# A change to a kernel

A Trainium2 kernel in Tile. Each change is traced through the code before it is run; then its result is given, and at the end why.

## The inputs

From the reference program:

~~~python
D_MODEL = 1024
BATCH = 1
SEQ = 256
DEPTH = 2
DEC_BATCH = 8
DEC_SEQ = 16
PAST_LEN = 512
CHUNK = 64
N_A_LAYERS = DEPTH // 2
N_B_LAYERS = DEPTH - N_A_LAYERS
SSM_EXPAND = 2
SSM_INNER = SSM_EXPAND * D_MODEL
SSM_HEAD_DIM = 64
SSM_HEADS = SSM_INNER // SSM_HEAD_DIM
SSM_STATE = 128
SSM_GROUPS = 8
SSM_HEADS_PER_GROUP = SSM_HEADS // SSM_GROUPS
CONV_WIDTH = 4
CONV_DIM = SSM_INNER + 2 * SSM_GROUPS * SSM_STATE
SSM_IN_DIM = SSM_INNER + CONV_DIM + SSM_HEADS
WINDOW = 128
WIN_CHUNKS = WINDOW // CHUNK
ATTN_HEADS = 16
KV_HEADS = 4
ATTN_HEAD_DIM = 64
Q_PER_KV = ATTN_HEADS // KV_HEADS
KV_DIM = KV_HEADS * ATTN_HEAD_DIM
PEER_HEADS = 8
PEER_NKEYS = 128
PEER_EXPERTS = PEER_NKEYS * PEER_NKEYS
PEER_QDIM = 256
PEER_HALF = PEER_QDIM // 2
PEER_TOPK = 16
PEER_TOKEN_BLOCK = 128
EPS = 1e-6
kernel_name = 'yoco_ssd_swa_sink_peer_stream_step'
~~~

The reference program's inputs, by name, type and shape:

~~~text
x_prompt: float32 [1, 256, 1024]
x_sample: float32 [8, 16, 1024]
state_ssm: float32 [1, 8, 32, 64, 128]
state_conv: float32 [1, 8, 3, 4096]
cache_k_win: float32 [8, 128, 4, 64]
cache_v_win: float32 [8, 128, 4, 64]
norm_mix: float32 [2, 1024]
norm_ffn: float32 [2, 1024]
norm_kv: float32 [1024]
norm_final: float32 [1024]
m_w_in: float32 [1, 1024, 6176]
m_conv_w: float32 [1, 4, 4096]
m_conv_b: float32 [1, 4096]
m_dt_bias: float32 [1, 32]
m_a_log: float32 [1, 32]
m_d_skip: float32 [1, 32]
m_norm: float32 [1, 2048]
m_w_out: float32 [1, 2048, 1024]
a_w_kv: float32 [1024, 512]
a_b_kv: float32 [512]
a_w_q: float32 [1, 1024, 1024]
a_b_q: float32 [1, 1024]
a_sinks: float32 [1, 16]
a_w_o: float32 [1, 1024, 1024]
a_b_o: float32 [1, 1024]
p_w_q: float32 [2, 1024, 2048]
p_sub_k1: float32 [2, 128, 128]
p_sub_k2: float32 [2, 128, 128]
p_u: float32 [2, 16384, 1024]
p_v: float32 [2, 16384, 1024]
~~~

## The kernel

This version passes the check below. Parts that the changes do not touch are left out, as marked.

~~~python
from contextlib import ExitStack, contextmanager
from itertools import chain
import concourse.bass as bass
import concourse.tile as tile
from concourse import mybir
from concourse.masks import make_identity
from concourse._compat import with_exitstack
F32 = mybir.dt.float32
F32R = mybir.dt.float32r
I32 = mybir.dt.int32
U32 = mybir.dt.uint32
BF16 = mybir.dt.bfloat16
F16 = mybir.dt.float16
AF = mybir.ActivationFunctionType
OP = mybir.AluOpType
AX = mybir.AxisListType
P = 128
D = 1024
KD = D // P
NB = 3
NP = 256
NT = NB * P
NSEQ = 8
HELD = (mybir.EngineType.PE, mybir.EngineType.DVE, mybir.EngineType.Activation)
TS = 16
# ... lines 26 to 29 left out
PH = 8
TOPK = 16
NKEY = 128
NEG = -1.0e30
# ... lines 34 to 58 left out
V_DUE = [82, 85, 90, 96, 103, 148, 156, 162, 167, 173, 178, 183, 188, 193, 199, 211,
# ... lines 60 to 62 left out
def encoder_step(ctx: ExitStack, tc: tile.TileContext, t_in, t_out):
# ... lines 64 to 66 left out
    def T(pl, shape, dt=F32, tag=None, bufs=None):
        n_names[0] += 1
        return pl.tile(shape, dt, tag=tag, name=f"{tag}_{n_names[0]}", **({} if bufs is None else {"bufs": bufs}))
    const = ctx.enter_context(tc.tile_pool(name="const", bufs=1))
# ... lines 71 to 74 left out
    pin = tc.keep_in_program_order
    @contextmanager
    def in_order(engines=HELD):
        traced = nc.cur_bb.bb.instructions
        n, last = len(traced), {}
        for i in traced:
            last[i.engine] = i
        kind = mybir.DependencyInfo(mybir.DependencyClass.NoSync, mybir.DependencyReason.DATA)
        yield
        for i in traced[n:]:
            if i.engine in engines:
                if i.engine in last:
                    tc.add_manual_dep(i, last[i.engine].name, kind, reason="in order")
                last[i.engine] = i
    def bank(shape):
        return T(psum, shape, F32, tag="bank", bufs=8)
# ... lines 91 to 94 left out
    ident = T(const, [P, P], F32, tag="ident")
    make_identity(nc, ident)
    ioh = T(const, [P, P], F16, tag="ioh")
    with tc.tile_pool(name="iota", bufs=1, side="right") as iota:
# ... lines 99 to 103 left out
    gcol = T(const, [P, 5, KD], F32, tag="gcol")
    sync.dma_start(gcol, t_in["g_cols"])
    same_q = T(const, [P, GR], F32, tag="same_q")
    T(const, [P, 24], F32, tag="fill")
    dve.tensor_reduce(same_q, ident.rearrange("p (q i) -> p q i", i=TG), axis=AX.X, op=OP.add)
    last_lo = [None]
    def split(hi, lo, raw, scale=None):
        hi32 = hi.bitcast(F32)
        if scale is None:
            act.copy(hi, raw)
            dve.tensor_tensor(lo, raw, hi32, op=OP.subtract)
        else:
            act.activation(hi, raw, AF.Copy, scale=scale)
            last_lo[0] = dve.scalar_tensor_tensor(lo, raw, scale, hi32, op0=OP.mult, op1=OP.subtract)
        return hi, lo
    more, turn_of = {}, {}
    def ring(n, dt, tag, bufs):
        if n == D and tag in more:
            pl, extra = more[tag]
            turn_of[tag] = (turn_of.get(tag, -1) + 1) % (bufs + extra)
            if turn_of[tag] >= bufs:
                return T(pl, [P, n], dt, tag=tag + "x", bufs=extra)
        return T(stream, [P, n], dt, tag=tag, bufs=bufs)
    def load_raw(src, n=D):
        raw = ring(n, F32, "raw", 4)
        sync.dma_start(raw, src)
        return raw
    def load_split(src, n=D):
        return split_raw(load_raw(src, n), n)
    def split_raw(raw, n=D):
        hi = ring(n, F32R, "hi", 2)
        lo = ring(n, F32R, "lo", 2)
        return split(hi, lo, raw)
    def gemm_cols(ps, wt, xhi, xlo, c0, c1):
        whi, wlo = wt
        for k in range(KD):
            s = slice(k * P, (k + 1) * P)
            pe.matmul(ps, whi[:, s], xhi[:, k, c0:c1], start=(k == 0), stop=False)
            pe.matmul(ps, whi[:, s], xlo[:, k, c0:c1], start=False, stop=False)
            pe.matmul(ps, wlo[:, s], xhi[:, k, c0:c1], start=False, stop=(k == KD - 1))
    def gemm_rows(accs, terms, first, last):
        for b, halves in enumerate(accs):
            n = halves[0].shape[-1]
            m = len(halves)
            for part in ([[hf] for hf in range(m)] if last else [range(m)]):
                for i, ((whi, wlo), xhi, xlo) in enumerate(terms):
                    st, sp = first and i == 0, last and i == len(terms) - 1
                    for x, w, s_, e_ in ((xhi(b), whi, st, False), (xhi(b), wlo, False, False), (xlo(b), whi, False, sp)):
                        for hf in part:
                            mm = pe.matmul(halves[hf], x, w[:, hf * n:(hf + 1) * n], start=s_, stop=e_)
                            if len(terms) > 1:
                                pin(mm)
    def gemm_row_loop(accs, terms):
        held, n = [], 0
        for term, more in terms:
# ... lines 159 to 162 left out
    class Norm:
# ... lines 164 to 168 left out
        def square(self, b, hf, out=None):
            act.activation(bank([P, 512]) if out is None else out, self.h[:, b, hf * 512:hf * 512 + 512], AF.Square,
                           scale=1.0 / 32, accum_out=self.s2[:, b, hf:hf + 1])
# ... lines 172 to 175 left out
        def scale(self, b, out, parts=1):
# ... lines 177 to 181 left out
        T(pl, [P, 56], F32, tag="fill")
    def open_h():
        hold["pool"] = tc.tile_pool(name="resid", bufs=1, side="right")
# ... lines 185 to 190 left out
    def mamba(h_src):
        with ExitStack() as c:
# ... lines 193 to 207 left out
            with tc.tile_pool(name="mxn", bufs=1) as xn_pool:
                xn = T(xn_pool, [P, NB, D], F32, tag="xn")
                nrm = Norm(h)
# ... lines 211 to 227 left out
            two = c.enter_context(tc.tile_pool(name="m2", bufs=2))
# ... lines 229 to 261 left out
            if True:
                def steps():
# ... lines 264 to 319 left out
                    pt = bank([P, P])
# ... lines 321 to 334 left out
                class Conv:
# ... lines 336 to 341 left out
                    def evict(self, ps):
# ... lines 343 to 348 left out
                        act.activation(self.cv[:, :CVW], xp[:, 0:CVW], AF.Identity, scale=convw[:, ci, 0:1],
                                       bias=convb[:, ci:ci + 1])
# ... lines 351 to 368 left out
                class Group:
# ... lines 370 to 485 left out
                    def fade_outer(self):
                        self.yo = T(two, [P, 2, 256], F32, tag="yo", bufs=1)
# ... lines 488 to 490 left out
                    def outputs(self, last=False):
                        if last:
# ... lines 493 to 500 left out
                    def add_outer(self):
                        for j in range(2):
                            for b in (1, 2):
                                pe.matmul(self.pY[j][:, b * P:(b + 1) * P], self.yo[:, b - 1, j * P:(j + 1) * P], ident,
                                          start=False, stop=(b == 2))
                    def gated(self, j):
                        if j == 0:
                            self.y = T(two, [P, 2, NT], F32, tag="y", bufs=1)
# ... lines 509 to 523 left out
                    def turn(self):
                        for j in range(2):
                            ct = 2 * self.g + j
                            split(yhi[:, ct], ylo[:, ct], self.y[:, j], scale=ng[:, ct:ct + 1])
# ... lines 528 to 532 left out
                    def s0_products(self, qs):
                        self.pss = {q: bank([P, 2, 256]) for q in qs}
                        for w in range(2):
                            for q in qs:
                                rows = slice(32 * q, 32 * q + 32)
                                pin(pe.matmul(self.pss[q][:, w], self.Bt[rows, 2 + w], self.xde[rows, 2],
                                              start=True, stop=True, tile_position=(32 * q, 0)))
                    def s0_sum(self):
                        for q, ps in self.pss.items():
# ... lines 542 to 556 left out
                next(st_)
# ... lines 558 to 560 left out
                next(st_, None)
# ... lines 562 to 583 left out
                for nm in ("k", "v"):
                    pin(pool.dma_start(t_out["sm_" + nm][:, 0:P - TS, :], t_in["cache_" + nm][:, TS:P, :]))
                raws = [load_raw(source(*tiles[i])) for i in range(2)]
                gs[2].fetch_ab()
                wt = split_raw(raws.pop(0))
                pend = None
                with in_order(HELD + (mybir.EngineType.Pool,)):
                    for i, (g, k) in enumerate(tiles):
                        c, p, nx = gs[g], gs[g - 1], gs[g + 1] if g + 1 < GROUPS else None
                        ps = bank([P, NT])
                        whi, wlo = wt
                        for kk in range(KD):
                            w = whi[:, kk * P:(kk + 1) * P]
                            pe.matmul(ps, w, xhi[:, kk], start=(kk == 0), stop=False)
                            pe.matmul(ps, w, xlo[:, kk], start=False, stop=False)
                        raws.append(load_raw(source(*tiles[i + 2]) if i + 2 < len(tiles)
# ... lines 600 to 602 left out
                        elif k == "x1" and nx:
                            nx.fetch_ab()
                        nhi, nlo = ring(D, F32R, "hi", 2), ring(D, F32R, "lo", 2)
                        raw = raws.pop(0)
                        act.copy(nhi, raw)
                        if pend and pend[0]:
                            pend[0].evict(pend[2])
                        elif pend:
# ... lines 611 to 616 left out
                        for kk in range(KD):
                            pe.matmul(ps, wlo[:, kk * P:(kk + 1) * P], xhi[:, kk], start=False, stop=(kk == KD - 1))
# ... lines 619 to 621 left out
                        dve.tensor_tensor(nlo, raw, nhi.bitcast(F32), op=OP.subtract)
# ... lines 623 to 627 left out
                        elif k == "c":
                            p.s0_fade()
                        elif k == "x0":
                            for j in range(2):
                                p.gated(j)
                        elif k == "x1":
# ... lines 634 to 636 left out
                        elif k == "z0":
                            p.s0_sum()
                        elif k == "z1":
# ... lines 640 to 647 left out
                        elif k == "x0":
                            c.spread()
                        elif k == "z1":
                            c.b_keep()
                        if k == "b":
                            c.BT = out = T(two, [P, NT], F32, tag="BT")
                        elif k == "c":
                            c.CT = out = T(two, [P, NT], F32, tag="CT")
                        elif k == "x0":
                            c.xs = T(two, [P, 2, NT], F32, tag="xs", bufs=1)
                        elif k == "z0":
                            c.zs = T(two, [P, 2, NT], F32, tag="zs", bufs=1)
                        if k[0] == "x":
                            out = c.xs[:, int(k[1])]
                        elif k[0] == "z":
# ... lines 663 to 669 left out
                        elif k == "c":
                            p.add_outer()
                        elif k == "x1":
                            p.s0_products(range(4))
                        elif k == "z0":
                            c.pairs()
                            c.b_turn()
                        else:
                            for b in range(NB):
                                c.x_turn(b)
                    act.activation(pend[1], pend[2], AF.Silu)
                    for b in range(NB):
                        gs[-1].x_scale(b)
                ready = [wt, split_raw(raws.pop(0))]
                last = gs[-1]
                accs = [[bank([P, 512]) for _ in range(2)] for _ in range(NB)]
                psq = []
                def out_terms():
                    for ct in range(16):
                        if ct == 2:
                            last.states()
                            last.outputs(True)
                        elif ct == 4:
                            last.finish()
                        elif ct == 5:
                            last.turn()
                        elif ct == 7:
                            last.carry(2)
                        elif ct == 9:
                            psq.append(bank([P, NB]))
                            for b in range(NB):
                                pe.matmul(psq[0][:, b:b + 1], ssq[:, b * P:(b + 1) * P], ones1[:, 0:1], start=True, stop=True)
                            last.store()
                            sync.dma_start(t_out["convs"], cst)
                        yield (ready[ct] if ct < 2 else load_split(t_in["w_out"][ct * P:(ct + 1) * P, :]),
                               lambda b, ct=ct: yhi[:, ct, b * P:(b + 1) * P],
                               lambda b, ct=ct: ylo[:, ct, b * P:(b + 1) * P]), 15 - ct
                gemm_row_loop(accs, out_terms())
                ry = T(small, [P, NB], F32, tag="ry")
                dve.tensor_scalar(ry, psq[0], 1.0 / INNER, EPS, op0=OP.mult, op1=OP.add)
                rs = T(small, [P, NB], F32, tag="rs")
                pool.tensor_tensor(rs, ry, mhalf, op=OP.pow)
                def add(b, hf):
                    hh = h[:, b, hf * 512:(hf + 1) * 512]
                    dve.scalar_tensor_tensor(hh, accs[b][hf], rs[:, b:b + 1], hh, op0=OP.mult, op1=OP.add)
                hold["add"] = add
    def attention():
        with ExitStack() as c:
            one = c.enter_context(tc.tile_pool(name="a1", bufs=1))
            two = c.enter_context(tc.tile_pool(name="a2", bufs=2))
            T(two, [P, 32], F32, tag="fill", bufs=1)
            h = hold["h"]
            bq = T(one, [P, 8], F32, tag="bq")
            bkv = T(one, [P, 512], F32, tag="bkv")
            snk = T(one, [P, 16], F32, tag="snk")
            nsnk = T(one, [P, 16], F32, tag="nsnk")
            snks = T(one, [P, 2], F32, tag="snks")
            nsnks = T(one, [P, 2], F32, tag="nsnks")
            T(one, [P, 8], F32, tag="fill")
            ck = T(one, [64, NSEQ, 4, P], F32, tag="ck")
            cv = T(one, [P, NSEQ, 256], F32, tag="cv")
            bo = T(one, [P, D], F32, tag="bo")
            def constants():
                def row(t, src):
                    pin(pool.dma_start(t, bass.AP(tensor=src.tensor, offset=src.offset, ap=[[0, P], [1, t.shape[-1]]])))
                pin(pool.dma_start(bq, t_in["b_q"]))
                row(bkv, t_in["b_kv"])
                row(snk, t_in["sinks"])
                pin(pool.dma_start(snks, t_in["sinks_s"]))
                pin(pool.dma_start(ck, t_in["ckT"]))
# ... lines 740 to 754 stand in the diff
                    pool.memset(maskS[:, s, P + s * TS:P + (s + 1) * TS], 0.0)
            oT = T(c.enter_context(tc.tile_pool(name="ao", bufs=1)), [P, 8, NT], F32, tag="oT")
            one = c.enter_context(tc.tile_pool(name="a4", bufs=1))
            qT = T(one, [P, 8, NT], F32, tag="qT")
            kv = T(one, [P, NB, 512], F32, tag="kv")
            qs = T(one, [64, NSEQ, 4, 4, TS], F32, tag="qs")
            kT = T(one, [P, 4, NT], F32, tag="kT")
            xpool = c.enter_context(tc.tile_pool(name="ax", bufs=1))
            kctx = tc.tile_pool(name="akx", bufs=1)
            kpool = kctx.__enter__()
            xn = oT.rearrange("p c t -> p (c t)").rearrange("p (b d) -> p b d", d=D)
            ends, nrm = hold.pop("end")
# ... lines 767 to 772 stand in the diff
                    if k not in turned:
                        turned[k] = bank([P, NT])
                    for b in bs:
                        pe.transpose(turned[k][:, b * P:(b + 1) * P], xn[:, b, k * P:(k + 1) * P], ident)
            with in_order():
# ... lines 778 to 901 stand in the diff
                        dve.tensor_copy(pT, pt)
                    else:
                        act.copy(pT, pt)
                    PT[u].append(pT)
            def values(u):
                kind, i, n = u
                pT = PT.pop(u)
                if kind == "p":
                    po = bank([P, 2, P])
                    nkb = (1, 2)[i]
# ... lines 912 to 919 stand in the diff
                    for s in range(2):
                        for h2 in range(2):
                            vs = slice((2 * n + h2) * 64, (2 * n + h2) * 64 + 64)
                            for kb in range(2):
                                v = cv[:, 2 * i + s, vs] if kb == 0 else kv[:, 2, 256 + vs.start:256 + vs.stop]
# ... lines 925 to 932 stand in the diff
            todo = []
            for n in range(4):
# ... lines 935 to 979 stand in the diff
            hold["add"] = add
    def peer(l):
        with ExitStack() as c:
            one = c.enter_context(tc.tile_pool(name="p1", bufs=1))
            eidU = T(one, [P, GR, TG], I32, tag="eidU")
            gU = T(one, [P, TG], F32, tag="gU")
            cU = T(one, [P, TG], F32, tag="cU")
            e1T = T(one, [P, NP, 2], F16, tag="e1T")
            e2T = T(one, [P, NP, 2], F16, tag="e2T")
            g2 = T(one, [P, NP, 2, 2], F16, tag="g2")
            gT = T(one, [P, P], F32, tag="gT")
            eidT = T(one, [P, P], I32, tag="eidT")
            HE = NKEY // 2
            gpools = [c.enter_context(tc.tile_pool(name="pg0", bufs=1))]
            G = [T(gpools[0], [P, HE, NP], F32, tag="G0"), None]
            qp0 = tc.tile_pool(name="pq0", bufs=1)
            qpool0 = qp0.__enter__()
            qp = tc.tile_pool(name="pq", bufs=1)
            qpool = qp.__enter__()
            gap = lambda n, i: T(qpool, [P, n // 4], F32, tag=f"gap{i}")
            sk = T(qpool0, [P, 2, P], F32, tag="sk")
            sync.dma_start(sk, t_in["sub_k"][l])
            qTp = T(qpool0, [P, 2 * PH, NP], F32, tag="qTp")
            gap(192, 0)
            qhi = T(qpool, [P, KD, NT], F32R, tag="qhi")
            qlo = T(qpool, [P, KD, NT], F32R, tag="qlo")
            gap(64, 1)
            grow = G[0][:, HE - 4:].rearrange("p e t -> p (e t)")
            src = t_in["ffn_rows"][l]
            sync.dma_start(grow, bass.AP(tensor=src.tensor, offset=src.offset, ap=[[0, P], [1, D]]))
            h = hold["h"]
            add = hold.pop("add")
            xn = [qTp[:, 4 * b:4 * b + 4].rearrange("p c t -> p (c t)") for b in range(NB)]
            lent = tc.tile_pool(name="pe0", bufs=1)
            lpool = lent.__enter__()
            more.update(hi=(lpool, 1), lo=(lpool, 1))
            turn_of.update(hi=1, lo=1)
            raws = [load_raw(t_in["p_w_q"][l, ct]) for ct in range(2)]
            nrm = Norm(h)
            def sums(b, hf):
                add(b, hf)
                nrm.square(b, hf, xn[b][:, hf * 512:hf * 512 + 512])
            turned = {}
            def turn(ks, bs):
                for k in ks:
                    if k not in turned:
                        turned[k] = bank([P, NT])
                    for b in bs:
                        pe.transpose(turned[k][:, b * P:(b + 1) * P], xn[b][:, k * P:(k + 1) * P], ident)
            spill = T(dram, [P, NB, D], F32, tag=f"hd{l}")
            with in_order():
                wq = [split_raw(raws[0])]
                sums(0, 0)
                sums(0, 1)
                sums(1, 0)
                nrm.rstd(0)
                nrm.scale(0, xn[0])
                sums(1, 1)
                sums(2, 0)
                nrm.rstd(1)
                sums(2, 1)
                nrm.scale(1, xn[1])
                nrm.rstd(2)
                nrm.scale(2, xn[2], 2)
                for b in range(2):
                    turn(range(6), [b])
# ... lines 1046 to 1048 left out
            xfctx = tc.tile_pool(name="pxf", bufs=1, side="right")
            xfpool = xfctx.__enter__()
            xf = T(xfpool, [P, KD, NP], F32, tag="xf")
            fill(xfpool)
            def exact(k):
                act.activation(xf[:, k], turned[k][:, :NP], AF.Copy, scale=gcol[:, 2 + l, k:k + 1])
            def ready(k):
                return split(qhi[:, k], qlo[:, k], turned[k], scale=gcol[:, 2 + l, k:k + 1])
            with in_order():
                turn(range(6), [2])
                ahead = [bank([P, NT]) for _ in range(2)]
                hi1 = ring(D, F32R, "hi", 2)
                lo1 = ring(D, F32R, "lo", 2)
                act.copy(hi1, raws[1])
                for k in range(KD):
# ... lines 1064 to 1067 left out
                    pe.matmul(ahead[0], wq[0][0][:, ks], qhi[:, k], start=(k == 0), stop=False)
                    pe.matmul(ahead[1], hi1[:, ks], qhi[:, k], start=(k == 0), stop=False)
                    pe.matmul(ahead[0], wq[0][0][:, ks], qlo[:, k], start=False, stop=False)
                    pe.matmul(ahead[1], hi1[:, ks], qlo[:, k], start=False, stop=False)
                    pe.matmul(ahead[0], wq[0][1][:, ks], qhi[:, k], start=False, stop=(k == KD - 1))
                    if k in (1, 2):
                        turn([k + 5], range(NB))
                for k in range(2, KD):
                    exact(k)
                dve.tensor_tensor(lo1, raws[1], hi1.bitcast(F32), op=OP.subtract)
                for k in range(KD):
                    pe.matmul(ahead[1], lo1[:, k * P:(k + 1) * P], qhi[:, k], start=False, stop=(k == KD - 1))
                wq.append(load_split(t_in["p_w_q"][l, 2]))
# ... lines 1081 to 1094 left out
            VS, CI, IX, ES = {}, {}, {}, {}
# ... lines 1096 to 1099 left out
            def top16(vals, idx, src):
                tmp = T(qpool, list(src.shape), F32, tag=f"tk{src.shape[-1]}", bufs=2)
# ... lines 1102 to 1106 left out
            def route(b, hd, q1, q2):
# ... lines 1108 to 1116 left out
                for i in range(2):
                    top16(v[:, i], IX[b][:, i, hd], ps[:, i])
                    yield
                cand = T(qpool, [P, NCAND], F32, tag="cand", bufs=2)
                for c0, i0, i1, n in ((0, 0, 2, 16), (32, 2, 8, 8), (80, 8, 16, 1)):
                    m = i1 - i0
                    dve.tensor_tensor(cand[:, c0:c0 + m * n].rearrange("p (a b) -> p a b", b=n),
# ... lines 1124 to 1126 left out
                yield
            def decode(b, hs):
# ... lines 1129 to 1144 left out
                dve.tensor_tensor(ij[:, 1], p, m, op=OP.subtract)
                yield
# ... lines 1147 to 1153 left out
                yield
# ... lines 1155 to 1157 left out
                yield
# ... lines 1159 to 1163 left out
                yield
            def group(tok, g):
                return tok.rearrange("p (c g r) -> p g c r", c=4, g=GR)[:, g]
            def route_end(b):
                vs = VS[b]
                g = T(qpool, [P, PH, TOPK], F32, tag="gate", bufs=1)
                dve.tensor_tensor(g, vs, vs[:, :, 0:1].to_broadcast([P, PH, TOPK]), op=OP.subtract)
                act.activation(g, g, AF.Exp)
                den = T(qpool, [P, PH], F32, tag="gden", bufs=1)
                dve.tensor_reduce(den, g, axis=AX.X, op=OP.add)
                dve.reciprocal(den, den)
                dve.tensor_tensor(g, g, den.unsqueeze(2).to_broadcast([P, PH, TOPK]), op=OP.mult)
                es = [ES[b][:, 0], ES[b][:, 1]]
                if b == 2:
                    dve.tensor_scalar(es[0], es[0], float(NKEY), float(l * NKEY * NKEY), op0=OP.mult, op1=OP.add)
                    dve.tensor_tensor(es[0], es[0], es[1], op=OP.add)
                for _ in range(DELAY[b == 2]):
                    yield
                rest = gT if b == 2 else T(qpool, [P, P], F32, tag="gcols")
                srcs = [(g, rest)]
                srcs += ([(es[0], eidT)] if b == 2 else
                         [(es[0], e1T[:, b * P:(b + 1) * P]), (es[1], e2T[:, b * P:(b + 1) * P])])
                ps = bank([P, 3, P])
                for i, (s_, d_) in enumerate(srcs):
                    pin(pe.transpose(ps[:, i], s_.rearrange("p h k -> p (h k)"), ident))
                for i, (s_, d_) in enumerate(srcs):
                    twice = len(d_.shape) == 3
                    dve.tensor_copy(d_, ps[:, i].unsqueeze(2).to_broadcast([P, P, 2]) if twice else ps[:, i])
                if b == 2:
# ... lines 1193 to 1197 left out
                    for _ in range(DELAY[1]):
                        yield
                    pu = bank([P, GR + 1, TG])
                    for g_ in range(GR + 1):
                        for q in range(GR):
                            pin(pe.matmul(pu[:, g_], lay[:, g_], ident[:, q * TG:(q + 1) * TG],
# ... lines 1204 to 1206 left out
                yield
                if b < 2:
                    bs = slice(b * P, (b + 1) * P)
                    dve.tensor_scalar(g2[:, bs, 0], rest.unsqueeze(2).to_broadcast([P, P, 2]), GSCALE, None, op0=OP.mult)
                    dve.scalar_tensor_tensor(rest, rest, GSCALE, g2[:, bs, 0, 0], op0=OP.mult, op1=OP.subtract)
                    dve.tensor_copy(g2[:, bs, 1], rest.unsqueeze(2).to_broadcast([P, P, 2]))
            def routing(b, query):
                for hd in range(PH):
                    while query(hd) is None:
                        yield
                    yield from route(b, hd, *query(hd))
                    if hd % 4 == 3:
                        yield from decode(b, slice(hd - 3, hd + 1))
                yield from route_end(b)
            def pull(gen, n):
                for _ in range(n):
                    if next(gen, gen) is gen:
                        return False
                return True
            qs = []
            sample = routing(2, lambda hd: qs[2 * hd:2 * hd + 2] if len(qs) > 2 * hd + 1 else None)
            def prompt_query(b):
                return lambda hd: ([qTp[:, 2 * hd + i, b * P:(b + 1) * P] for i in range(2)]
                                   if len(qs) > 2 * hd + 1 else None)
            prompt = chain(routing(0, prompt_query(0)), routing(1, prompt_query(1)))
            for ct in range(2 * PH):
                if ct < 2:
                    ps = ahead[ct]
                else:
                    ps = bank([P, NT])
                    gemm_cols(ps, wq[1] if ct == 2 else load_split(t_in["p_w_q"][l, ct]), qhi, qlo, 0, NT)
                qs.append(T(qpool, [P, P], F32, tag="qs", bufs=4))
                act.copy(qs[ct], ps[:, NP:])
                act.copy(qTp[:, ct], ps[:, :NP])
                pull(sample, 2)
                if ct >= EARLY[0]:
# ... lines 1243 to 1245 left out
            def gather(tile_, tab, idx):
                pool.indirect_dma_start(out=tile_, out_offset=None, in_=tab,
                                        in_offset=bass.IndirectOffsetOnAxis(ap=idx, axis=0))
                return tile_
            def fetch_u(k):
                if k < P:
                    g, j = divmod(k, TG)
                    extra = k % 4 == 3 and k >= more.get("u", P)
                    tile_ = T(lpool, [P, D], F32, tag="gathx", bufs=1) if extra else T(one, [P, D], F32, tag="gath", bufs=3)
                    urows[k] = gather(tile_, t_in["p_u"], eidU[:, g, j:j + 1])
            def fetch_v(n, s):
                half, e = slot = tuple(v_slot(n, s))
                taken[slot] = 2 * NKEY + HE
                room[0] -= 1
                tile_ = G[half][:, e:e + 4].rearrange("p e t -> p (e t)")
# ... lines 1261 to 1278 left out
            def u_item(k):
# ... lines 1280 to 1284 left out
                tile_ = urows.pop(k)
# ... lines 1286 to 1400 left out
            accs, tail = [], []
# ... lines 1402 to 1456 left out
            def quads(s):
# ... lines 1458 to 1460 left out
                first = 4 * sum(d < 2 * HE for d in V_DUE)
# ... lines 1462 to 1500 left out
            gpools.append(c.enter_context(tc.tile_pool(name="pg1", bufs=1)))
# ... lines 1502 to 1513 left out
            for e2 in range(HE):
                if mult:
                    w_mult(*mult.pop())
                nxt = u_weights(HE + e2 + 1) if e2 < HE - 1 else v_weights(0)
# ... lines 1518 to 1535 left out
            lpool = (lent := tc.tile_pool(name="pe1", bufs=1, side="right")).__enter__()
# ... lines 1537 to 1542 left out
            for e2 in range(2 * HE):
# ... lines 1544 to 1564 left out
                if e2 == AHEAD - 1:
# ... lines 1566 to 1568 left out
                    nrm = Norm(h)
# ... lines 1570 to 1577 left out
    def final():
        with tc.tile_pool(name="f0", bufs=1) as low, tc.tile_pool(name="f1", bufs=1) as one:
# ... lines 1580 to 1582 left out
            ends, nrm = hold.pop("end")
# ... lines 1584 to 1679 left out
    t_in = {k: nc.dram_tensor(f"in_{k}", v.shape, _mybir.dt.from_np(v.dtype), kind="ExternalInput").ap()
            for k, v in arrays.items()}
# ... lines 1682 to 1686 left out
~~~

## The check

Each version is built for the chip and then run in the instruction-level simulator with its race detector on. The run must end, and the outputs must be finite and agree with the reference within bounds. A version can fail by a data race, a semaphore race, a deadlock, NaN or inf, wrong values, a read of memory that it has not written, or a refusal by the build. The simulator fills memory that was never written with NaN and refuses most reads of bytes that still belong to an earlier tile. Tile gives a tile its slot at its first write; tiles of one tag take their slots in the order in which the code first writes them, while other ready work may be reordered; a deadlock over slots is found when the kernel is built.

## Change 1, to the kernel above

~~~diff
--- before.py
+++ after.py
@@ -740,15 +740,8 @@
                 pin(pool.dma_start(cv, t_in["cache_v"].rearrange("s k d -> k s d")))
                 row(bo, t_in["b_o"])
             idb = T(one, [P, P], BF16, tag="idb")
-            mask0 = T(one, [P, 2, P], BF16, tag="mask0")
-            mask1 = T(one, [P, 2, NP], BF16, tag="mask1")
             maskS = T(one, [P, NSEQ, NP], BF16, tag="maskS")
             def masked():
-                pool.memset(mask0, 0.0)
-                pool.memset(mask0[0:64, :, 64:128], NEG)
-                pool.memset(mask1, 0.0)
-                pool.memset(mask1[0:64, :, 192:256], NEG)
-                pool.memset(mask1[64:128, :, 0:64], NEG)
                 pool.memset(maskS[:, :, 0:P], 0.0)
                 pool.memset(maskS[:, :, P:], NEG)
                 for s in range(NSEQ):
@@ -767,6 +760,17 @@
             khi, klo = [T(kpool, [P, KD, NT], F32R, tag="xhi0"), T(kpool, [P, KD, NT], F32R, tag="xlo0")]
             qhi, qlo = [T(xpool, [P, KD, NT], F32R, tag="xhi1"), T(xpool, [P, KD, NT], F32R, tag="xlo1")]
             kw = {0: load_raw(t_in["w_kv"][0:P, :], 512)}
+            stream_of = [t_in["w_q"][ct] for ct in range(8)] + [t_in["w_o"][ct * P:(ct + 1) * P, :]
+                                                               for ct in (0, 1, 2, 3, 0, 1, 2, 3, 4, 5, 6, 7)]
+            ahead_, wts = [], []
+            def load_ahead(n):
+                while stream_of and len(ahead_) < n:
+                    ahead_.append(load_raw(stream_of.pop(0)))
+            def step_weights():
+                load_ahead(2)
+                if ahead_:
+                    wts.append(split_raw(ahead_.pop(0)))
+                    load_ahead(2)
             turned = {}
             def turn(ks, bs):
                 for k in ks:
@@ -778,124 +782,159 @@
                 nrm.scale(2, xn[:, 2])
                 nrm.rstd(0)
                 ends(1, 0)
-                hi0 = ring(512, F32R, "hi", 2)
-                lo0 = ring(512, F32R, "lo", 2)
-                act.copy(hi0, kw[0])
                 ends(1, 1)
                 nrm.scale(0, xn[:, 0])
                 nrm.rstd(1)
-                dve.tensor_tensor(lo0, kw[0], hi0.bitcast(F32), op=OP.subtract)
                 nrm.scale(1, xn[:, 1], 2)
+                hi0 = ring(512, F32R, "hi", 2)
+                lo0 = ring(512, F32R, "lo", 2)
+                split(hi0, lo0, kw[0])
                 for b, n in ((2, 3), (0, 2), (1, 1)):
                     for _ in range(n):
                         turn(range(5), [b])
                 wt = hi0, lo0
                 accs = [[bank([P, 512])] for _ in range(NB)]
+                def kv_part(k):
+                    return split(khi[:, k], klo[:, k], turned[k], scale=gcol[:, 4, k:k + 1])
+                def q_part(k):
+                    return split(qhi[:, k], qlo[:, k], turned[k], scale=gcol[:, 1, k:k + 1])
+                kv_part(0)
                 for k in range(KD):
-                    split(khi[:, k], klo[:, k], turned[k], scale=gcol[:, 4, k:k + 1])
-                    nxt = load_split(t_in["w_kv"][(k + 1) * P:(k + 2) * P, :], 512) if k < KD - 1 else None
                     if k:
-                        split(qhi[:, k - 1], qlo[:, k - 1], turned[k - 1], scale=gcol[:, 1, k - 1:k])
+                        q_part(k - 1)
+                    if k < KD - 1:
+                        nxt = load_split(t_in["w_kv"][(k + 1) * P:(k + 2) * P, :], 512)
+                        kv_part(k + 1)
+                    else:
+                        q_part(k)
+                        step_weights()
                     gemm_rows(accs, [(wt, lambda b: khi[:, k, b * P:(b + 1) * P], lambda b: klo[:, k, b * P:(b + 1) * P])],
                               k == 0, k == KD - 1)
                     wt = nxt
                     if 1 <= k < 4:
                         turn([k + 4], DONE)
-                split(qhi[:, KD - 1], qlo[:, KD - 1], turned[KD - 1], scale=gcol[:, 1, KD - 1:KD])
+                def q_tile(ct):
+                    whi, wlo = wts.pop(0)
+                    ps = bank([P, NT])
+                    for k in range(KD):
+                        w = whi[:, k * P:(k + 1) * P]
+                        pe.matmul(ps, w, qhi[:, k], start=(k == 0), stop=False)
+                        pe.matmul(ps, w, qlo[:, k], start=False, stop=False)
+                    yield
+                    for k in range(KD):
+                        pe.matmul(ps, wlo[:, k * P:(k + 1) * P], qhi[:, k], start=False, stop=(k == KD - 1))
+                    q_out.append((ct, ps))
+                    yield
+                def q_evict():
+                    while q_out:
+                        ct, ps = q_out.pop(0)
+                        act.activation(qT[:, ct], ps, AF.Identity, bias=bq[:, ct:ct + 1])
+                        n, g2 = divmod(ct, 2)
+                        for half in range(2):
+                            dve.tensor_copy(qs[:, :, n, 2 * g2 + half],
+                                            qT[64 * half:64 * half + 64, ct, NP:].rearrange("p (s t) -> p s t", t=TS))
+                def k_turn(n):
+                    ps = bank([P, NT])
+                    for r2 in range(2):
+                        for b in range(NB):
+                            pe.matmul(ps[64 * r2:64 * r2 + 64, b * P:(b + 1) * P], kv[:, b, n * 64:(n + 1) * 64], ident,
+                                      start=True, stop=True)
+                    return ps
+                with tc.issue_after(nrm.last.ins):
+                    masked()
+                    constants()
+                q_out = []
+                for _ in q_tile(0):
+                    pass
+                for b in range(NB):
+                    dve.tensor_tensor(kv[:, b], accs[b][0], bkv, op=OP.add)
+                step_weights()
                 dve.tensor_copy(idb, ident)
-            with tc.issue_after(nrm.last.ins):
-                masked()
-                constants()
+                dve.tensor_scalar(nsnk, snk, -1.0, None, op0=OP.mult)
+                dve.tensor_scalar(nsnks, snks, -1.0, None, op0=OP.mult)
+                q_evict()
+                pk = k_turn(0)
+                act.copy(kT[:, 0], pk)
+                for _ in q_tile(1):
+                    pass
+                step_weights()
+                q_evict()
+                for n in range(1, 4):
+                    pk = k_turn(n)
+                    act.copy(kT[:, n], pk)
             kctx.__exit__(None, None, None)
-            def q_tile(ct):
-                ps = bank([P, NT])
-                gemm_cols(ps, load_split(t_in["w_q"][ct]), qhi, qlo, 0, NT)
-                act.activation(qT[:, ct], ps, AF.Identity, bias=bq[:, ct:ct + 1])
-                n, g2 = divmod(ct, 2)
-                for half in range(2):
-                    dve.tensor_copy(qs[:, :, n, 2 * g2 + half],
-                                    qT[64 * half:64 * half + 64, ct, NP:].rearrange("p (s t) -> p s t", t=TS))
-            q_tile(0)
-            q_tile(1)
-            for b in range(NB):
-                dve.tensor_tensor(kv[:, b], accs[b][0], bkv, op=OP.add)
-            dve.tensor_scalar(nsnk, snk, -1.0, None, op0=OP.mult)
-            dve.tensor_scalar(nsnks, snks, -1.0, None, op0=OP.mult)
-            for n in range(4):
-                ps = bank([P, NT])
-                for r2 in range(2):
-                    for b in range(NB):
-                        pe.matmul(ps[64 * r2:64 * r2 + 64, b * P:(b + 1) * P], kv[:, b, n * 64:(n + 1) * 64], ident,
-                                  start=True, stop=True)
-                act.copy(kT[:, n], ps)
             pool.dma_start(t_out["pr_k"], kv[:, 1, 0:256])
             pool.dma_start(t_out["pr_v"], kv[:, 1, 256:512])
             for i, nm in enumerate(("k", "v")):
                 for s in range(NSEQ):
                     pool.dma_start(t_out["sm_" + nm][s, P - TS:P, :],
                                    kv[s * TS:(s + 1) * TS, 2, i * 256:(i + 1) * 256])
-            P_, PT, SC = {}, {}, {}
-            LAG = 2
-            def masks(u):
+            SM, PT, live = {}, {}, {}
+            def scores(u):
                 kind, i, n = u
                 if kind == "p":
-                    m = (mask0, mask1)[i]
-                    SC[u] = [bank(m.shape) for _ in range(2)]
-                else:
-                    m = maskS[:, 2 * i:2 * i + 2]
-                    SC[u] = [bank([P, 2, NP])]
-                for ps in SC[u]:
-                    pin(pe.matmul(ps, idb, m, start=True, stop=False))
-            def scores(u):
-                kind, i, n = u
-                pss = SC.pop(u)
-                if kind == "p":
                     nk = (P, NP)[i]
+                    pss = [bank([P, 2, nk]) for _ in range(2)]
                     for j in range(2):
                         for par in range(2):
                             hf = slice(64 * par, 64 * par + 64)
-                            pin(pe.matmul(pss[par][:, j], qT[hf, 2 * n + j, i * P:(i + 1) * P], kT[hf, n, 0:nk],
-                                          start=False, stop=(j == 1)))
+                            pe.matmul(pss[par][:, j], qT[hf, 2 * n + j, i * P:(i + 1) * P], kT[hf, n, 0:nk],
+                                      start=True, stop=True)
                     sink, nsink = (t[:, 4 * n:4 * n + 4].rearrange("p (j r) -> p r j", r=2) for t in (snk, nsnk))
                 else:
                     nk = NP
+                    pss = [bank([P, 2, NP])]
+                    pe.matmul(pss[0], idb, maskS[:, 2 * i:2 * i + 2], start=True, stop=False)
                     for s in range(2):
                         for part in range(2):
                             for h2 in range(2):
                                 lhs = qs[:, 2 * i + s, 2 * n + h2].rearrange("p g t -> p (g t)")
                                 k_ = kT[0:64, 2 * n + h2, NP:] if part else ck[:, 2 * i + s, 2 * n + h2]
-                                pin(pe.matmul(pss[0][64 * h2:64 * h2 + 64, s, part * P:part * P + P], lhs, k_,
-                                              start=False, stop=(s + part == 2)))
+                                pe.matmul(pss[0][64 * h2:64 * h2 + 64, s, part * P:part * P + P], lhs, k_,
+                                          start=False, stop=(s + part == 2))
                     sink, nsink = (t[:, n:n + 1].unsqueeze(2).to_broadcast([P, 1, 2]) for t in (snks, nsnks))
+                live[u] = pss, nk, sink, nsink
+            def largest(u):
+                kind, i, n = u
+                pss, nk, sink, nsink = live[u]
                 m = len(pss)
                 nm, es, den = [T(two, [P, 2, 2], F32, tag=nm_, bufs=4)[:, :m] for nm_ in ("nm", "es", "den")]
                 for q, ps in enumerate(pss):
+                    if kind == "p":
+                        dve.memset(ps[0:64, :, nk - 64:nk], NEG)
+                        if i:
+                            dve.memset(ps[64:128, :, 0:64], NEG)
                     dve.tensor_reduce(nm[:, q], ps, axis=AX.X, op=OP.max)
                 dve.scalar_tensor_tensor(nm, nm, -0.125, nsink, op0=OP.mult, op1=OP.min)
                 dve.tensor_tensor(es, sink, nm, op=OP.add)
-                act.activation(es, es, AF.Exp)
+                live[u] = pss, nk, nm, es, den
+            def exps(u):
+                pss, nk, nm, es, den = live[u]
                 sms = []
                 for q, ps in enumerate(pss):
-                    sm = T(two, [P, 512], F32, tag="sm", bufs=2 * (LAG + 2))[:, :2 * nk].rearrange(
-                        "p (n k) -> p n k", k=nk)
+                    sm = T(two, [P, 512], F32, tag="sm", bufs=8)[:, :2 * nk].rearrange("p (n k) -> p n k", k=nk)
                     for j in range(2):
                         act.activation(sm[:, j], ps[:, j], AF.Exp, bias=nm[:, q, j:j + 1], scale=0.125,
                                        accum_out=den[:, q, j:j + 1])
                     sms.append(sm)
+                act.activation(es, es, AF.Exp)
+                live[u] = sms, es, den
+            def shares(u):
+                sms, es, den = live.pop(u)
                 dve.tensor_tensor(den, den, es, op=OP.add)
                 dve.reciprocal(den, den)
                 for q, sm in enumerate(sms):
                     for j in range(2):
                         dve.tensor_scalar(sm[:, j], sm[:, j], den[:, q, j:j + 1], None, op0=OP.mult)
-                P_[u] = sms
+                SM[u] = sms
             def transposes(u):
                 PT[u] = []
-                for q, sm in enumerate(P_.pop(u)):
+                for q, sm in enumerate(SM.pop(u)):
                     nkb = sm.shape[2] // P
                     pt = bank([P, 2, nkb, P])
                     for j in range(2):
                         for kb in range(nkb):
-                            pin(pe.transpose(pt[:, j, kb], sm[:, j, kb * P:(kb + 1) * P], ident))
+                            pe.transpose(pt[:, j, kb], sm[:, j, kb * P:(kb + 1) * P], ident)
                     pT = T(two, [P, 512], F32, tag="pT", bufs=4)[:, :2 * nkb * P].rearrange(
                         "p (n k q) -> p n k q", k=nkb, q=P)
                     if q or u[0] == "s":
@@ -912,8 +951,8 @@
                     for j in range(2):
                         for kb in range(nkb):
                             for h2 in range(2):
-                                pin(pe.matmul(po[64 * h2:64 * h2 + 64, j], kv[:, kb, 256 + n * 64:256 + (n + 1) * 64],
-                                              pT[h2][:, j, kb], start=(kb == 0), stop=(kb == nkb - 1)))
+                                pe.matmul(po[64 * h2:64 * h2 + 64, j], kv[:, kb, 256 + n * 64:256 + (n + 1) * 64],
+                                          pT[h2][:, j, kb], start=(kb == 0), stop=(kb == nkb - 1))
                     act.copy(oT[:, 2 * n:2 * n + 2, i * P:(i + 1) * P], po)
                 else:
                     po = bank([P, 2, 2, 2, TS])
@@ -925,8 +964,7 @@
                                 for g2 in range(2):
                                     rhs = pT[0][:, s, kb, 64 * h2:64 * h2 + 64].rearrange(
                                         "p (a b t) -> p b a t", b=2, t=TS)[:, g2]
-                                    pin(pe.matmul(po[64 * g2:64 * g2 + 64, s, h2], v, rhs, start=(kb == 0),
-                                                  stop=(kb == 1)))
+                                    pe.matmul(po[64 * g2:64 * g2 + 64, s, h2], v, rhs, start=(kb == 0), stop=(kb == 1))
                     for s in range(2):
                         t0 = NP + (2 * i + s) * TS
                         act.copy(oT[:, 4 * n:4 * n + 4, t0:t0 + TS], po[:, s].rearrange("p n a t -> p (n a) t"))
@@ -935,45 +973,68 @@
                 todo += [("p", b, n) for b in range(2)]
                 if n % 2:
                     todo += [("s", s, n // 2) for s in range(NSEQ // 2)]
+            N = len(todo)
             q_at = {0: 2, 1: 3, 3: 4, 5: 5, 7: 6, 8: 7}
+            o_at = {N - 4: [0], N - 3: [1], N - 2: [2], N - 1: [3], N: [0, 1], N + 1: [2], N + 2: [3]}
             late = c.enter_context(tc.tile_pool(name="a3", bufs=1))
             ohi = T(late, [P, 8, NT], F32R, tag="ohi")
             olo = T(late, [P, 8, NT], F32R, tag="olo")
+            extra = c.enter_context(tc.tile_pool(name="a5", bufs=1))
+            more.update(hi=(extra, 1), lo=(extra, 1))
+            turn_of.update(hi=1, lo=1)
             accs = []
-            def out_split(ct):
-                split(ohi[:, ct], olo[:, ct], oT[:, ct])
-            def out_term(ct):
-                return (load_split(t_in["w_o"][ct * P:(ct + 1) * P, :]),
-                        lambda b: ohi[:, ct, b * P:(b + 1) * P], lambda b: olo[:, ct, b * P:(b + 1) * P])
-            first = len(todo) - 4
-            for i in range(len(todo) + LAG + 1):
-                if i in (5, 6, 7):
-                    pin(dve.tensor_tensor(h[:, i - 5], h[:, i - 5], bo, op=OP.add))
-                if i < len(todo):
-                    masks(todo[i])
-                if 0 <= i - LAG < len(todo):
-                    transposes(todo[i - LAG])
-                if i < len(todo):
-                    scores(todo[i])
-                if 0 <= i - LAG - 1 < len(todo):
-                    values(todo[i - LAG - 1])
-                if i in q_at:
-                    q_tile(q_at[i])
-                if i == first - 1:
-                    accs += [[bank([P, 512]) for _ in range(2)] for _ in range(2)]
-                if 0 <= i - first < 4:
-                    ct = i - first
-                    out_split(ct)
-                    gemm_rows(accs, [out_term(ct)], ct == 0, False)
-            accs.append([bank([P, 512]) for _ in range(2)])
-            for ct in range(4, 8):
-                out_split(ct)
-            shift = lambda term: (term[0], lambda b: term[1](b + 2), lambda b: term[2](b + 2))
-            for ct in range(4):
-                gemm_rows(accs[2:], [shift(out_term(ct))], ct == 0, False)
-            gemm_rows(accs, [out_term(4)], False, False)
-            gemm_rows(accs, [out_term(5)], False, False)
-            gemm_rows(accs, [out_term(6), out_term(7)], False, True)
+            def out_split(ct, c0=0, c1=NT):
+                split(ohi[:, ct, c0:c1], olo[:, ct, c0:c1], oT[:, ct, c0:c1])
+            def out_term(ct, b0=0):
+                return (wts.pop(0), lambda b: ohi[:, ct, (b0 + b) * P:(b0 + b + 1) * P],
+                        lambda b: olo[:, ct, (b0 + b) * P:(b0 + b + 1) * P])
+            with in_order():
+                for i in range(N + 3):
+                    q_evict()
+                    if 0 <= i - 1 < N:
+                        shares(todo[i - 1])
+                    if 0 <= i - 2 < N:
+                        transposes(todo[i - 2])
+                    if i < N:
+                        scores(todo[i])
+                    if i in q_at:
+                        tile_ = q_tile(q_at[i])
+                        next(tile_)
+                    if i < N:
+                        largest(todo[i])
+                    if i == N - 4:
+                        accs += [[bank([P, 512]) for _ in range(2)] for _ in range(2)]
+                    if i == N:
+                        accs.append([bank([P, 512]) for _ in range(2)])
+                    if i < N:
+                        exps(todo[i])
+                    for ct in o_at.get(i, ())[:1]:
+                        lo_ = i >= N
+                        gemm_rows(accs[2:] if lo_ else accs[:2], [out_term(ct, 2 * lo_)], ct == 0, False)
+                        step_weights()
+                    if 0 <= i - 3 < N:
+                        values(todo[i - 3])
+                    for ct in o_at.get(i, ())[1:]:
+                        gemm_rows(accs[2:], [out_term(ct, 2)], False, False)
+                        step_weights()
+                    if i in q_at:
+                        next(tile_)
+                        step_weights()
+                    if i in (5, 6, 7):
+                        dve.tensor_tensor(h[:, i - 5], h[:, i - 5], bo, op=OP.add)
+                    if N - 5 <= i < N - 1:
+                        out_split(i - (N - 5))
+                    elif N - 1 <= i < N + 1:
+                        for ct in (4, 5) if i == N - 1 else (6, 7):
+                            out_split(ct, 0, NP)
+                for ct in range(4, 8):
+                    out_split(ct, NP, NT)
+                step_weights()
+                for ct in (4, 5):
+                    gemm_rows(accs, [out_term(ct)], False, False)
+                    step_weights()
+                gemm_rows(accs, [out_term(6), out_term(7)], False, True)
+                more.clear()
             def add(b, hf):
                 hh = h[:, b, hf * 512:(hf + 1) * 512]
                 dve.tensor_tensor(hh, hh, accs[b][hf], op=OP.add)
~~~

### Trace

1. The hunks in order.
- Masks: mask0 and mask1 (512 + 1024 B) and their Pool memsets go; maskS stays.
- New `stream_of`, `ahead_`, `wts`, `load_ahead`, `step_weights`: tags raw, hi, lo.
- K/V block: the hi0/lo0 split moves later, and splits run one k ahead. `q_tile` becomes a two-part generator. Constants, kv add, q tiles 0 and 1 and kT move inside `in_order`.
- Scores: prompt units start with `start=True` and are masked by `dve.memset` in PSUM. The unit splits into scores, largest, exps and shares.
- Values: pins go.
- Main loop: `in_order`, new pool a5 (hix, lox, 8192 B), new schedule for splits and output terms, `more.clear()`.

2. Mask geometry. Block 0 has nk=128, so `ps[0:64, :, nk - 64:nk]` is columns 64:128, as in mask0. Block 1 gives 192:256 for rows 0:64 and 0:64 for rows 64:128, as in mask1. The write is F32 from VectorE, the 4-byte width that the Trainium skill's PSUM page requires. It precedes the reduce, and exps reads after it. A row's maximum is over unmasked keys, and exp at about -1.25e29 gives 0, finite.

3. Does the second `start=True` in a bank spoil column block j=0? The Trainium skill's PSUM page says that `first_mm` clears bits, not data. Each prompt block is one complete matmul, so nothing accumulates afterwards. Parity 0 (rows 0:64) writes only pss[0] and parity 1 only pss[1], so two row tiles never share a score bank. Sample units keep their idb starter and then add from rows 0:64. The lost pins there are covered by the `in_order` chain on PE.

4. K/V loop banks, eight slots. Before k=0: turned 0..4 plus accs 3 = 8. k=1: `q_part(0)` is the last read of turned[0], then turn 5: 4+3+1=8. k=2: turned[1] ends, turn 6, 8. k=3: turned[2] ends, turn 7, 8. k=7: q_part 6 and 7 finish the turned banks, and kv_part(7) ran at k=6. wt at k=7 is the `nxt` made at k=6, the right rows. Program order is itself a feasible order.

5. After the loop: accs 3 + q0 = 4, the kv add frees three, q_evict frees one. `k_turn(0)` reads kv after the add. bkv, snk and snks DMAs are traced before their readers. They are Pool work behind `nrm.last`, which needs nothing from the held tail, so no cycle arises there. qT and qs are written by q_evict from `q_out`, which is bound before the first q_tile runs.

6. Weight stream. Entries: 8 + 12 = 20. Steps: one at k=7 (q0), then q1, q2; i=0,1,3,5,7,8 make q3..q7 and o0; i=12..15 make o1,o2,o3,o0; i=16 makes o1,o2; i=17 o3; i=18 o4; after the loop o5; then o6, o7. Total 20. Pops: i=12..15 use o0..o3 on accs[:2]; i=16 uses o0, o1, i=17 o2, i=18 o3 on accs[2:], with b0=2. The finish uses o4..o7. Every pop meets its own ct.

7. Rings. raw: two ahead plus the one being split is 3 of 4. hi at k=7: w_kv7 and q0, 2 of 2. After `turn_of.update(hi=1)`, q3 goes to hix, q4 and q5 to hi, q6 to hix, and so on. At most two weights are live when one is split (o4,o5; o5,o6; o6,o7), and a hix tile returns only three splits later: q3's matmuls end at i=1, before q6 is split at i=5. No slot is wanted while a later instruction must free it.

8. Query readiness, N=16. Units: 0..3 prompt n=0,1; 4..7 sample n=0; 8..11 prompt n=2,3; 12..15 sample n=1. Unit 2 needs q2, q3: q3 is issued at i=1 and evicted at the top of i=2. Unit 8 needs q4, q5 (i=3, 5). Unit 10 needs q6, q7: evicted at i=8 and 9. Unit 12 has all.

9. Output splits. i=11 splits ct 0 over all columns: sample units 4..7 had values at i=7..10. ct 1..3 at i=12..14, each one trip before its gemm. i=15 takes ct 4,5 columns 0:256; units 8,9 had values at 11,12. i=16 takes ct 6,7; units 10,11 at 13,14. Columns 256:384 come after i=18, when unit 15 has its values. No column of ohi or olo is read before it is written.

10. Main-loop banks and temporaries. A middle trip, i=8: pt comes and goes, scores 2, q 1, freed by exps and the next q_evict; po 1. i=12..15: accs 4 plus at most one score bank and one passing bank. i=16..18: accs 6 plus one pt or po at a time, 7. sm: units i, i-1 at most, 4 of 8. pT: units i-3 and i-2, 4 of 4 at the transposes, freed by values. nm, es, den last until shares one trip later, 2 of 4. The `live` tuple lengths agree at each unpack: 4, 5, 3.

11. Space, since a5 adds 8192 B. a1: 35328 without the masks (2304 small rows, ck 16384, cv 8192, bo 4096, idb 256, maskS 4096). a2: 25088. oT 12288; a4 32768; ax 24576; a3 24576; a5 8192; stream 32768; h 12288. Sum 207872. Printed const tiles and the resid fill add about 1280: 209152 against about 208 KiB. Most of the other const and small tiles are left out, so about 3,700 B remain for them. The printed lines show no overflow.

12. `more`: an entry for hi left by the previous peer would have sent the passing attention's loads into a pool already closed, and `more.clear()` runs before peer sets its own hi and lo. Where more["u"] is set is left out. The a5 pool outlives its last readers in the final gemm.

13. Aliases: oT serves as xn until turn 7 at k=3, and its first new write is in values at i=3, on the same tile and so tracked. ohi and olo may take khi's bytes, last read in the k=7 gemm. The bo adds to h at i=5..7 sit ahead of `add`.

14. Weighing: no printed line yields a race, a stale read or a cycle. The riskiest new access is the PSUM memset over the finished scores, closed by its place before the `tensor_reduce` on the same tile. The remaining risk is the margin of about 3,700 B, then the tight eight-bank count. The forecast is that the version passes.

Verdict before the run: it passes the check (chance of passing: 80 in 100).

### Result

The version passed the check. It also gave the right result on a Trainium2 chip.

## Why change 1 passed

A near version read memory that it had not written, or went out of bounds:

~~~text
RuntimeError: Attempt to read data for sbuf tensor bkv_2535_15176 (id: 2071) accessed memory that's potentially conflicting with
  - eidU_614_3731 (line 69, id: 417)
  - gU_615_3732 (line 69, id: 418)
  - cU_616_3733 (line 69, id: 419)
  - e1T_617_3734 (line 69, 
~~~

From that version to this one:

~~~diff
--- before.py
+++ after.py
@@ -841,4 +841,7 @@
                                       start=True, stop=True)
                     return ps
+                with tc.issue_after(nrm.last.ins):
+                    masked()
+                    constants()
                 q_out = []
                 for _ in q_tile(0):
@@ -860,7 +863,4 @@
                     pk = k_turn(n)
                     act.copy(kT[:, n], pk)
-            with tc.issue_after(nrm.last.ins):
-                masked()
-                constants()
             kctx.__exit__(None, None, None)
             pool.dma_start(t_out["pr_k"], kv[:, 1, 0:256])
~~~

The version holds because every attention constant is traced as written before the moved code reads it. This change pulls `dve.tensor_tensor(kv[:, b], accs[b][0], bkv, op=OP.add)`, the two `dve.tensor_scalar` lines for `nsnk` and `nsnks`, and `q_evict()` (which reads `bq`) up into the K/V block. The only write of `bkv` is `row(bkv, t_in["b_kv"])` inside `constants()`, so that call must come first.

In the near version `masked()` and `constants()` stood after the last `act.copy(kT[:, n], pk)`, behind all of those reads. Its message reports that a read of `bkv` touched bytes that potentially conflict with `eidU`, `gU`, `cU` and others, which are tiles of `peer`. The reading instruction is not named; it is likely the kv add, the only printed reader.

The deciding rule is the check's: a tile gets its slot at its first write, and most reads of an earlier tile's bytes are refused. Dependencies follow the traced accesses, so a later write cannot be what an earlier read waits for.

The passing version puts `with tc.issue_after(nrm.last.ins):` with both calls before `q_out = []`. Each read then depends on its DMA. In the kernel before the change, `constants()` also preceded the kv add.

The trace in hindsight. Step 5 decided it: "bkv, snk and snks DMAs are traced before their readers" is exactly what the near version broke, though step 14 ranked the PSUM memset as riskier.

Step 10 is false in "2 of 4": `shares(todo[i - 1])` runs before `largest(todo[i])`, and `nm` is last read in `exps`, so in program order one tile of each of `nm`, `es` and `den` is live, 1 of 4.

The other counts recompute, among them 20 weight entries, 207872 B and eight banks at k=1 to 3. The pass settles the margin of about 3,700 B and the bank count. Steps 5, 11 and 12 rested partly on left-out lines: where `nrm.last` is set, most of the other const and small tiles, and where `more["u"]` is set.

To carry over. When compute that reads bias or constant tiles is moved earlier in a Tile kernel, check that the call which first writes those tiles is traced before the moved reads, even when it sits inside a helper such as `constants()`.
